# Second-branch output projection moved to seven-product block pairs, with its operands and the merged activations re-placed in SBUF

A Trainium2 kernel in Tile, reviewed for correctness before it was run.

## The reference

~~~python
import math
import jax, jax.numpy as jnp
from jax import lax
import numpy as np
D_MODEL = 1024
BATCH = 1
SEQ = 1024
DEPTH = 1
GLA_HEADS = 4
GLA_DK = D_MODEL // 2
GLA_DV = D_MODEL
GLA_HK = GLA_DK // GLA_HEADS
GLA_HV = GLA_DV // GLA_HEADS
GLA_RANK = 16
GLA_TAU = 16.0
GLA_CHUNK = 64
SB_HEADS = 8
SB_WIDTH = D_MODEL
SB_HD = SB_WIDTH // SB_HEADS
SB_BLOCK = 128
N_BRANCH = 2
EPS = 1e-6
SPLIT_SIZES = [GLA_DK, GLA_DK, GLA_DV, GLA_DV, GLA_RANK,
               SB_WIDTH, SB_WIDTH, SB_WIDTH, SB_WIDTH, N_BRANCH * D_MODEL]
SPLIT_IDX = [int(v) for v in np.cumsum(SPLIT_SIZES)[:-1]]
IN_COLS = int(sum(SPLIT_SIZES))
kernel_name = "gla_stickbreaking_gated_hybrid"
def rmsnorm(x, g):
    xf = x.astype(jnp.float32)
    y = xf * lax.rsqrt(jnp.mean(xf * xf, axis=-1, keepdims=True) + EPS)
    return y.astype(x.dtype) * g
def gla_chunked(q, k, v, log_a):
    B, T, H, dk = q.shape
    dv = v.shape[-1]
    C = GLA_CHUNK
    n = T // C
    def to_chunks(a):
        return a.reshape(B, n, C, H, a.shape[-1]).transpose(0, 3, 1, 2, 4).astype(jnp.float32)
    qc, kc, vc, la = to_chunks(q), to_chunks(k), to_chunks(v), to_chunks(log_a)
    bcum = jnp.cumsum(la, axis=3)
    b_last = bcum[:, :, :, -1:, :]
    qe = qc * jnp.exp(bcum) * (dk ** -0.5)
    ke = kc * jnp.exp(-bcum)
    kd = kc * jnp.exp(b_last - bcum)
    mask = jnp.tril(jnp.ones((C, C), jnp.float32))
    attn = jnp.einsum('bhnid,bhnjd->bhnij', qe, ke) * mask
    o_intra = jnp.einsum('bhnij,bhnjv->bhniv', attn, vc)
    def step(S, inp):
        q_i, k_i, v_i, d_i = inp
        o = jnp.einsum('bhid,bhdv->bhiv', q_i, S)
        S = d_i[..., None] * S + jnp.einsum('bhjd,bhjv->bhdv', k_i, v_i)
        return S, o
    xs = (jnp.moveaxis(qe, 2, 0), jnp.moveaxis(kd, 2, 0), jnp.moveaxis(vc, 2, 0),
          jnp.moveaxis(jnp.exp(b_last[:, :, :, 0, :]), 2, 0))
    S0 = jnp.zeros((B, H, dk, dv), jnp.float32)
    _, o_inter = lax.scan(step, S0, xs)
    o = o_intra + jnp.moveaxis(o_inter, 0, 2)
    return o.transpose(0, 2, 3, 1, 4).reshape(B, T, H, dv)
def stick_breaking(q, k, v):
    B, T, H, d = q.shape
    qh = q.transpose(0, 2, 1, 3)
    kh = k.transpose(0, 2, 1, 3)
    vh = v.transpose(0, 2, 1, 3)
    scale = 1.0 / math.sqrt(d)
    outs = []
    for i in range(T // SB_BLOCK):
        L = (i + 1) * SB_BLOCK
        qb = qh[:, :, i * SB_BLOCK:L]
        z = jnp.einsum('bhqd,bhkd->bhqk', qb, kh[:, :, :L]).astype(jnp.float32) * scale
        tpos = i * SB_BLOCK + jnp.arange(SB_BLOCK)[:, None]
        spos = jnp.arange(L)[None, :]
        causal = spos < tpos
        log1m = jnp.where(causal, jax.nn.log_sigmoid(-z), 0.0)
        between = lax.cumsum(log1m, axis=3, reverse=True) - log1m
        A = jnp.where(causal, jnp.exp(jax.nn.log_sigmoid(z) + between), 0.0)
        outs.append(jnp.einsum('bhqk,bhkd->bhqd', A.astype(vh.dtype), vh[:, :, :L]))
    o = jnp.concatenate(outs, axis=2)
    return o.transpose(0, 2, 1, 3)
def setup_inputs(seed: int = 0) -> dict:
    key = jax.random.key(seed)
    ks = jax.random.split(key, 12)
    f = jnp.float32
    x = jax.random.normal(ks[0], (BATCH, SEQ, D_MODEL), f)
    norm_g = 1.0 + 0.02 * jax.random.normal(ks[1], (D_MODEL,), f)
    w_in = jax.random.normal(ks[2], (D_MODEL, IN_COLS), f) * D_MODEL ** -0.5
    w_dec_up = jax.random.normal(ks[3], (GLA_RANK, GLA_DK), f) * GLA_RANK ** -0.5
    b_dec = 0.1 * jax.random.normal(ks[4], (GLA_DK,), f)
    gla_norm_g = 1.0 + 0.02 * jax.random.normal(ks[5], (GLA_HV,), f)
    w_pa = jax.random.normal(ks[6], (GLA_DV, D_MODEL), f) * GLA_DV ** -0.5
    w_pb = jax.random.normal(ks[7], (SB_WIDTH, D_MODEL), f) * SB_WIDTH ** -0.5
    b_gate = 0.01 * jax.random.normal(ks[8], (N_BRANCH * D_MODEL,), f)
    w_o = jax.random.normal(ks[9], (D_MODEL, D_MODEL), f) * D_MODEL ** -0.5
    final_g = 1.0 + 0.02 * jax.random.normal(ks[10], (D_MODEL,), f)
    return {"x": x, "norm_g": norm_g, "w_in": w_in, "w_dec_up": w_dec_up, "b_dec": b_dec,
            "gla_norm_g": gla_norm_g, "w_pa": w_pa, "w_pb": w_pb, "b_gate": b_gate,
            "w_o": w_o, "final_g": final_g}
def reference(x, norm_g, w_in, w_dec_up, b_dec, gla_norm_g, w_pa, w_pb, b_gate, w_o, final_g):
    B, T, _ = x.shape
    for _layer in range(DEPTH):
        h = rmsnorm(x, norm_g)
        proj = h @ w_in
        (g_q, g_k, g_v, g_gate, g_rank,
         s_q, s_k, s_v, s_gate, m_logits) = jnp.split(proj, SPLIT_IDX, axis=-1)
        log_a = jax.nn.log_sigmoid((g_rank @ w_dec_up + b_dec).astype(jnp.float32)) / GLA_TAU
        o_gla = gla_chunked(g_q.reshape(B, T, GLA_HEADS, GLA_HK),
                            g_k.reshape(B, T, GLA_HEADS, GLA_HK),
                            g_v.reshape(B, T, GLA_HEADS, GLA_HV),
                            log_a.reshape(B, T, GLA_HEADS, GLA_HK)).astype(x.dtype)
        o_gla = rmsnorm(o_gla, gla_norm_g).reshape(B, T, GLA_DV) * jax.nn.silu(g_gate)
        y_a = o_gla @ w_pa
        o_sb = stick_breaking(s_q.reshape(B, T, SB_HEADS, SB_HD),
                              s_k.reshape(B, T, SB_HEADS, SB_HD),
                              s_v.reshape(B, T, SB_HEADS, SB_HD))
        o_sb = o_sb.reshape(B, T, SB_WIDTH) * jax.nn.silu(s_gate)
        y_b = o_sb @ w_pb
        gates = jax.nn.sigmoid(m_logits + b_gate).reshape(B, T, N_BRANCH, D_MODEL)
        merged = gates[:, :, 0] * y_a + gates[:, :, 1] * y_b
        x = x + merged @ w_o
    return rmsnorm(x, final_g)
_drawn_inputs = setup_inputs
def setup_inputs(seed=0):
    import zlib
    import numpy as np
    out = dict(_drawn_inputs(seed))
    spreads = {}
    factors = {'norm_g': 3.724, 'b_dec': 4.247, 'gla_norm_g': 23.771, 'b_gate': 27.805, 'final_g': 8.518}
    for name, (base, spread) in spreads.items():
        noise = np.random.default_rng([zlib.crc32(name.encode()), seed]).standard_normal(out[name].shape)
        drawn = base * np.exp(spread * noise) if base else spread * noise
        out[name] = __import__('jax').numpy.asarray(drawn.astype(out[name].dtype))
    for name, factor in factors.items():
        out[name] = (out[name] * factor).astype(out[name].dtype)
    return out
~~~

## The kernel before

This version passed the check below.

Parts that the change does not touch are left out, as marked.

~~~python
import math
from contextlib import ExitStack
import concourse.bass as bass
import concourse.tile as tile
from concourse import mybir
from concourse._compat import with_exitstack
from concourse.masks import make_identity
F32 = mybir.dt.float32
F32R = mybir.dt.float32r
AF = mybir.ActivationFunctionType
ALU = mybir.AluOpType
PSUM = bass.MemoryType.PSUM
P = 128
T = 1024
D = 1024
KB = D // P
NT = T // P
HALF = 512
EPS = 1e-6
GLA_H = 4
SB_H = 8
DV = 256
CH = 64
NCH = T // CH
TAU = 16.0
RANK = 16
C_GQ, C_GK, C_GV, C_GG, C_GR = 0, 512, 1024, 2048, 3072
C_SQ, C_SK, C_SV, C_SG, C_MA, C_MB = 3088, 4112, 5136, 6160, 7184, 8208
SB_PLAN = [(0, 0), (0, 0), (0, 0), (0, 1), (0, 0), (0, 0), (1, 0), (0, 1)]
BANKS = {"pp": 3, "z": 2}
WARM = (13, 10)
EDGE = 224
SCRATCH = 1024
class Line:
    def __init__(self, items):
        self.items = list(items)
    def run(self, n=None):
        while self.items and (n is None or n > 0 or not self.items[0][1]):
            f, unit = self.items.pop(0)
            f()
            if unit and n is not None:
                n -= 1
class Pairs:
    def __init__(self, jobs):
        self.jobs = [j() for j in jobs]
        self.at = 0
        for j in self.jobs[:2]:
            j["load"]()
        for s in range(3):
            self.jobs[0]["split"][s]()
    def run(self, n=None):
        while self.at < 7 * len(self.jobs) and (n is None or n > 0):
            i, u = divmod(self.at, 7)
            nxt = self.jobs[i + 1] if i + 1 < len(self.jobs) else None
            if u == 0:
                self.jobs[i]["split"][3]()
            elif nxt and u in (2, 4, 6):
                nxt["split"][u // 2 - 1]()
            if u == 1 and i + 2 < len(self.jobs):
                self.jobs[i + 2]["load"]()
            self.jobs[i]["unit"](u)
            self.at += 1
            if n is not None:
                n -= 1
@with_exitstack
def hybrid_layer(ctx: ExitStack, tc: tile.TileContext, x, norm_g, w_in, w_up, b_dec,
                 gla_g, w_pa, w_pb, b_gate, w_o, final_g, out):
    nc = tc.nc
    x2 = x[0]
    o2 = out[0]
    inv_sqrt = 1.0 / math.sqrt(P)
    edge = ctx.enter_context(tc.tile_pool(name="edge", bufs=1, side="right"))
    edge.tile([P, EDGE // 4], F32, tag="edge", name="edge")
    const = ctx.enter_context(tc.tile_pool(name="const", bufs=1))
    dram = ctx.enter_context(tc.tile_pool(name="dram", bufs=1, space=bass.MemoryType.DRAM))
    ps = ctx.enter_context(tc.tile_pool(name="ps", bufs=2, space=PSUM))
    sw = ctx.enter_context(tc.tile_pool(name="sw", bufs=3, reuse_waits="tile"))
    ev = ctx.enter_context(tc.tile_pool(name="ev", bufs=5, reuse_waits="tile"))
    hp = ctx.enter_context(tc.tile_pool(name="hp", bufs=1, side="right", reuse_waits="tile"))
    def dram_set(nm, count, shape, dt=F32):
        return [dram.tile(shape, dt, tag=f"{nm}{i}", name=f"d_{nm}{i}") for i in range(count)]
    d_q, d_k = (dram_set(nm, SB_H, [P, 2, T]) for nm in "qk")
    d_v = dram_set("v", SB_H, [P, NT, 2, P])
    d_sg = dram_set("sg", SB_H, [P, T])
    d_osb = dram_set("osb", SB_H, [P, T])
    d_gq, d_gk, d_e1, d_e2 = (dram_set(nm, GLA_H, [P, T]) for nm in ("gq", "gk", "e1", "e2"))
    d_gv = dram_set("gv", GLA_H, [P, NT, 2, DV])
    d_gg = dram_set("gg", GLA_H, [P, 2, T])
    d_ogl = dram_set("ogl", GLA_H, [P, 2, T])
    d_ga, d_gb, d_ma = (dram_set(nm, KB, [P, T]) for nm in ("ga", "gb", "ma"))
    d_a21 = dram_set("a21", 2, [P, 4, HALF])
    ident = const.tile([P, P], F32, tag="ident", name="ident")
    make_identity(nc, ident)
    warm = ps.tile([P, HALF], F32, tag="av", name="warm", bufs=1)
# ... lines 95 to 98 left out
    nhalf = const.tile([P, 1], F32, tag="nhalf", name="nhalf")
    nc.gpsimd.memset(nhalf, -0.5)
    vcol = const.tile([P, 22], F32, tag="vcol", name="vcol")
    def load_cols(vrow):
# ... lines 103 to 105 left out
        pt = ps.tile([P, HALF], F32, tag="tr", name="vcol_ps")
        nc.tensor.transpose(pt[:, 0:22], vrow, ident[0:22, 0:22])
        nc.vector.tensor_copy(vcol, pt[:, 0:22])
    def split(src, hi, lo, eng=nc.vector):
        nc.scalar.activation(hi, src, AF.Copy)
        eng.tensor_sub(lo, src, hi.bitcast(F32))
    def half(n):
        return slice(n * HALF, (n + 1) * HALF)
    def raw_tile():
        return sw.tile([P, KB, DV], F32, tag="raw", name="raw", bufs=2)
    def w_tile(s):
        return sw.tile([P, KB, P], F32R, tag="w" + s, name="w" + s)
    def load_w(w, c0, eng=nc.vector):
        raw = raw_tile()[:, :, 0:P]
        nc.sync.dma_start(raw, w[:, c0:c0 + P].rearrange("(k p) c -> p k c", p=P))
        hi, lo = w_tile("h"), w_tile("l")
        split(raw, hi, lo, eng)
        return hi, lo
    def load_w256(w, c0):
        raw = raw_tile()
        nc.sync.dma_start(raw, w[:, c0:c0 + DV].rearrange("(k p) c -> p k c", p=P))
        res = []
        for i in range(2):
            hi, lo = (w_tile(s).rearrange("p k c -> p (k c)").rearrange("p (k c) -> p k c", c=DV) for s in "hl")
            split(raw[:, 4 * i:4 * i + 4], hi, lo)
            res.append((hi, lo))
        return res
    def proj_t(w, quads, n, tag="pp"):
        whi, wlo = w
        pt = ps.tile([P, HALF], F32, tag=tag, name=tag, bufs=BANKS[tag])
        for kb in range(KB):
            q = quads[n, kb % 2]
            h_, l_ = q[0][:, kb // 2], q[1][:, kb // 2]
            nc.tensor.matmul(pt, whi[:, kb], h_, start=kb == 0, stop=False)
            nc.tensor.matmul(pt, whi[:, kb], l_, start=False, stop=False)
            nc.tensor.matmul(pt, wlo[:, kb], h_, start=False, stop=kb == KB - 1)
        return pt
    def proj_n(ws, quads, tb, n=DV):
        pt = ps.tile([P, HALF], F32, tag="pp", name="pp", bufs=3)
        cs = slice(tb % 4 * P, (tb % 4 + 1) * P)
        for kb in range(KB):
            q = quads[tb // 4, kb % 2]
            h_, l_ = q[0][:, kb // 2, cs], q[1][:, kb // 2, cs]
            whi, wlo = ws(kb)
            nc.tensor.matmul(pt[:, 0:n], h_, whi, start=kb == 0, stop=False)
            nc.tensor.matmul(pt[:, 0:n], h_, wlo, start=False, stop=False)
            nc.tensor.matmul(pt[:, 0:n], l_, whi, start=False, stop=kb == KB - 1)
        return pt[:, 0:n]
    def rows_of(ws):
        return lambda kb: (ws[kb // 4][0][:, kb % 4], ws[kb // 4][1][:, kb % 4])
    def rstd_of(ssq, inv_n, r):
        nc.vector.tensor_scalar(r, ssq, inv_n, EPS, op0=ALU.mult, op1=ALU.add)
        nc.gpsimd.tensor_tensor(r, r, nhalf, op=ALU.pow)
    def pair_job(w, c0, evict):
        t = {}
        def load():
            raw = raw_tile()
            nc.sync.dma_start(raw, w[:, c0:c0 + DV].rearrange("(k p) c -> p k c", p=P))
            b = raw.rearrange("p (j two) (e c) -> p two e j c", two=2, c=P)
            tt = sw.tile([P, 4, 4, P], F32, tag="tt", name="tt", bufs=1)
            t2, t1, t3, t4 = (tt[:, i] for i in range(4))
            nc.gpsimd.tensor_sub(t1, b[:, 0, 1], b[:, 0, 0])
            nc.gpsimd.tensor_sub(t2, b[:, 1, 1], t1)
            nc.gpsimd.tensor_sub(t3, b[:, 1, 1], b[:, 0, 1])
            nc.gpsimd.tensor_sub(t4, b[:, 1, 0], t2)
            t["b"], t["tt"] = b, tt
        def two(nm, src):
            hi, lo = (w_tile(s).rearrange("p k c -> p (k c)").rearrange("p (e j c) -> p e j c", e=2, c=P)
                      for s in "hl")
            split(src, hi, lo)
            for e in range(2):
                t[nm[e]] = (hi[:, e], lo[:, e])
        def b22():
            hi, lo = (sw.tile([P, 4, P], F32R, tag="d" + s, name="d" + s, bufs=1) for s in "hl")
            split(t["b"][:, 1, 1], hi, lo)
            t["B22"] = hi, lo
        splits = [lambda: two(("B11", "B21"), t["b"][:, :, 0]), lambda: two(("T2", "T1"), t["tt"][:, 0:2]),
                  b22, lambda: two(("T3", "T4"), t["tt"][:, 2:4])]
        def product(bank, b, a, first=False):
            if first:
                t[bank] = ps.tile([P, HALF], F32, tag="pp", name="pp", bufs=3)
            pt, (bh, bl), (ah, al) = t[bank], t[b], comb[a]
            for j in range(4):
                nc.tensor.matmul(pt, bh[:, j], ah[:, j], start=first and j == 0, stop=False, skip_group_check=True)
                nc.tensor.matmul(pt, bh[:, j], al[:, j], start=False, stop=False, skip_group_check=True)
                nc.tensor.matmul(pt, bl[:, j], ah[:, j], start=False, stop=j == 3, skip_group_check=True)
        def keep(nm, bank):
            t[nm] = ev.tile([P, HALF], F32, tag="f", name="f")
            nc.scalar.activation(t[nm], t[bank], AF.Copy)
        def unit(u):
            if u == 0:
                product("x", "B11", "A11", first=True)
                keep("s1", "x")
            elif u == 1:
                product("y", "B21", "A12", first=True)
                evict(0, 0, t["y"], t["s1"])
            elif u == 2:
                product("x", "T2", "S2")
                keep("s2", "x")
            elif u == 3:
                product("z", "T1", "S1", first=True)
                keep("s5", "z")
            elif u == 4:
                product("x", "T3", "S3")
                evict(1, 1, t["x"], t["s5"])
            elif u == 5:
                product("z", "B22", "S4")
                evict(1, 0, t["z"], t["s2"])
            else:
                product("x", "T4", "A22")
                evict(0, 1, t["x"], None)
        return lambda: {"load": load, "split": splits, "unit": unit}
    def total(bank, add):
        if add is None:
            return bank
        nc.vector.tensor_add(add, bank, add)
        return add
    def stage():
        return ev.tile([P, 2, HALF], F32R, tag="o", name="o", bufs=3)
    def quarter(pool, nm, tag):
        return tuple(pool.tile([P, 4, HALF], F32R, tag=tag + s, name=nm + s, bufs=1) for s in "hl")
    SIDE = {(0, 0): "a11", (0, 1): "a12", (1, 1): "a22"}
    def quads_in(last_pool, nm):
        q = {k: quarter(hp, nm + tag, tag) for k, tag in SIDE.items()}
        q[1, 0] = quarter(last_pool, nm + "a21", "a21")
        return q
    s_ctx = ExitStack()
    sp = s_ctx.enter_context(tc.tile_pool(name="sp", bufs=1, side="right", reuse_waits="tile"))
    SLOTS = ["s2h", "s2l", "s1h", "s1l", "s3h", "s3l", "s4h", "s4l"]
    def slot(i, shape, name, dt=F32):
        n = math.prod(shape[1:])
        return (sp.tile([P, 4, HALF], dt, tag=SLOTS[i], name=name, bufs=1)
                .rearrange("p a b -> p (a b)")[0:shape[0], 0:n])
    a21_ctx = ExitStack()
    a21p = a21_ctx.enter_context(tc.tile_pool(name="a21p", bufs=1, side="right", reuse_waits="tile"))
    hq = quads_in(a21p, "h")
    comb = {"A11": hq[0, 0], "A12": hq[0, 1], "A22": hq[1, 1]}
    rcode = const.tile([P, NT, RANK], F32, tag="rcode", name="rcode")
    VR = DV + RANK
    vst = {}
    def store_v(key, i, tb):
        st = vst.pop((key, tb // 2)) if tb % 2 else None
        if st is not None:
            for e in range(2):
                nc.sync.dma_start(d_v[2 * i + e][:, tb - 1:tb + 1], st[:, :, :, e * P:(e + 1) * P].bitcast(F32))
    def v_stage(key, tb):
        if tb % 2 == 0:
            vst[key, tb // 2] = (stage().rearrange("p a b -> p (a b)")
                                 .rearrange("p (t s c) -> p t s c", t=2, s=2))
        return vst[key, tb // 2][:, tb % 2]
    with tc.tile_pool(name="p0", bufs=3, reuse_waits="tile") as p0:
        gb = p0.tile([P, D], F32, tag="gb", name="gb", bufs=1)
# ... lines 258 to 265 left out
        def load_vr(i):
            raw = raw_tile().rearrange("p a b -> p (a b)")[:, 0:4 * VR].rearrange("p (k c) -> p k c", c=VR)
            hi, lo = (slot(4 + 2 * i + s, [P, 4 * VR], "vw", F32R).rearrange("p (k c) -> p k c", c=VR)
                      for s in range(2))
            rows = w_in[4 * i * P:(4 * i + 4) * P, :]
            nc.sync.dma_start(raw[:, :, 0:DV], rows[:, C_SV:C_SV + DV].rearrange("(k p) c -> p k c", p=P))
            nc.sync.dma_start(raw[:, :, DV:VR], rows[:, C_GR:C_GR + RANK].rearrange("(k p) c -> p k c", p=P))
            return raw, hi, lo
        xss, rs = {}, {}
        def norm_a(tb):
            ssq = p0.tile([P, 1], F32, tag="ssq", name="ssq")
            xs = xss[tb] = p0.tile([P, D], F32, tag="xs", name="xs")
            nc.scalar.activation(xs, xts[tb], AF.Square, accum_out=ssq)
            r = rs[tb] = p0.tile([P, 1], F32, tag="r", name="r")
            rstd_of(ssq, 1.0 / D, r)
        def norm_b(tb):
            nc.vector.scalar_tensor_tensor(xss[tb], xts.pop(tb), rs.pop(tb), gb,
                                           op0=ALU.mult, op1=ALU.mult)
        ws0 = [load_vr(0), load_vr(1)]
        for tb in range(1, NT):
            load_x(tb)
        def first_v(tb):
            pt = proj_n(rows_of(ws0), hq, tb, VR)
            st = v_stage(0, tb)
            split(pt[:, 0:DV], st[:, 0], st[:, 1])
            store_v(0, 0, tb)
            nc.vector.tensor_copy(rcode[:, tb], pt[:, DV:VR])
        def turn_x(tb):
            xs = xss.pop(tb).rearrange("p (j two c) -> p two j c", two=2, c=P)
            for g in range(2):
                pt = ps.tile([P, HALF], F32, tag="tr", name="tr")
# ... lines 297 to 319 left out
        load_cols(p0.tile([22, P], F32, tag="vrow", name="vrow", bufs=1))
    v_ctx = ExitStack()
    vw = v_ctx.enter_context(tc.tile_pool(name="vw", bufs=2, reuse_waits="tile"))
    vws, vraw = {}, {}
    def v_load(c0, key):
        vraw[key] = raw_tile()
        nc.sync.dma_start(vraw[key], w_in[:, c0:c0 + DV].rearrange("(k p) c -> p k c", p=P))
    def v_split(key, i):
        hi, lo = ((vw.tile([P, 4, DV], F32R, tag="v" + s, name="v" + s) if i else
# ... lines 329 to 341 left out
    ebl = const.tile([P, GLA_H, NCH], F32, tag="ebl", name="ebl")
# ... lines 343 to 365 left out
    U = [u2[h // 2][:, h % 2 * T:(h % 2 + 1) * T] for h in range(GLA_H)]
    E = [e2[h // 2][:, h % 2 * T:(h % 2 + 1) * T] for h in range(GLA_H)]
    def stack(dst, src, rows):
        for r0, part in zip((0, 32, 64), rows):
            if part == "h":
# ... lines 371 to 373 left out
    def code(n):
        if n == 0:
            stack(wst, wup, "hlh")
        pt = ps.tile([P, HALF], F32, tag="tr", name="tr")
# ... lines 378 to 380 left out
    def logit(h):
        for n in range(2):
            pt = ps.tile([P, HALF], F32, tag="tr", name="tr")
# ... lines 384 to 388 left out
    def decay_b(h):
        nc.scalar.activation(E[h], E[h], AF.Ln, bias=1.0)
        nc.vector.scalar_tensor_tensor(E[h], U[h], 0.0, E[h], op0=ALU.min, op1=ALU.subtract)
    def decay_c(h):
        nc.vector.tensor_tensor_scan(U[h], rmask, E[h], 0.0, op0=ALU.mult, op1=ALU.add)
    def decay_d(h):
        nc.scalar.activation(E[h], U[h], AF.Exp, scale=1.0 / TAU)
# ... lines 396 to 401 left out
    def fresh(nm):
        f[nm] = ev.tile([P, HALF], F32, tag="f", name="f")
        return f[nm]
    def whole(nm, q, j):
        return lambda: nc.gpsimd.tensor_add(fresh(nm), q[0][:, j].bitcast(F32), q[1][:, j].bitcast(F32))
    def sum2(nm, a, b, op=ALU.subtract):
        return lambda: nc.gpsimd.tensor_tensor(fresh(nm), f[a], f[b], op=op)
    def part(nm, j):
        def go():
            if nm not in comb:
                comb[nm] = quarter(sp, nm, nm.lower())
            split(f[nm], comb[nm][0][:, j], comb[nm][1][:, j])
        return go
    line = [[] for _ in range(36)]
    for j in range(4):
        ops = [whole("a21", hq[1, 0], j), whole("a22", hq[1, 1], j), sum2("S1", "a21", "a22", ALU.add),
               whole("a11", hq[0, 0], j), sum2("S3", "a11", "a21"), sum2("S2", "S1", "a11"),
               whole("a12", hq[0, 1], j), sum2("S4", "a12", "S2")]
        for i, op in enumerate(ops):
            line[8 * j + i].append(op)
        for i, nm in ((2, "S1"), (4, "S3"), (5, "S2"), (7, "S4")):
            line[8 * j + i + 3].insert(0, part(nm, j))
    manual = ExitStack()
    manual.enter_context(tc.manual_schedule(engines={mybir.EngineType.Activation, mybir.EngineType.DVE}))
    for a in range(2):
        v_split(vjobs[0][0], a)
    st.run(1)
    for i, s in enumerate("hl"):
        nc.sync.dma_start(d_a21[i], hq[1, 0][i].bitcast(F32))
    for fn, hs in ((code, ((0,), (1,))), (logit, ((0, 1), (2, 3))), (decay_a, ((0, 1), (2, 3))),
                   (decay_b, ((0,), (1,), (2,), (3,))), (decay_c, ((0,), (1,), (2,), (3,))),
                   (decay_d, ((0,), (1,), (2,), (3,))), (decay_e, ((0, 1, 2, 3),))):
        for group in hs:
            for h in group:
                fn(h)
            st.run(1)
    for ops in line:
        for op in ops:
            op()
        st.run(1)
    manual.close()
    def qk_pair(c0, i, dst):
        def evict(J, n, bank, add):
            v = total(bank, add)
            o = stage()
            split(v, o[:, 0], o[:, 1])
            nc.sync.dma_start(dst[2 * i + J][:, :, half(n)], o.bitcast(F32))
        return pair_job(w_in, c0 + i * DV, evict)
    def gqk_pair(c0, i, scale, d_e, dst):
        def evict(J, n, bank, add):
            h = 2 * i + J
            e = ev.tile([P, HALF], F32, tag="f", name="f")
            nc.sync.dma_start(e, d_e[h][:, half(n)])
            nc.vector.scalar_tensor_tensor(e, total(bank, add), scale, e, op0=ALU.mult, op1=ALU.mult)
            nc.sync.dma_start(dst[h][:, half(n)], e)
        return pair_job(w_in, c0 + i * DV, evict)
    def silu(v, dst):
        o = stage().bitcast(F32)
        nc.scalar.activation(o[:, 0], v, AF.Sigmoid)
        nc.vector.tensor_mul(o[:, 1], v, o[:, 0])
        nc.sync.dma_start(dst, o[:, 1])
    def gg_pair(h):
        return pair_job(w_in, C_GG + h * DV,
                        lambda J, n, bank, add: silu(total(bank, add), d_gg[h][:, J, half(n)]))
    def merge_pair(c0, i, b0, dst):
        def evict(J, n, bank, add):
            eb = 2 * i + J
            o = stage().bitcast(F32)
            nc.scalar.activation(o[:, 0], total(bank, add), AF.Sigmoid, bias=vcol[:, b0 + eb:b0 + eb + 1])
            nc.sync.dma_start(dst[eb][:, half(n)], o[:, 0])
        return pair_job(w_in, c0 + i * DV, evict)
    def gla_qk(i):
        return [gqk_pair(C_GQ, i, inv_sqrt, d_e1, d_gq), gqk_pair(C_GK, i, 1.0, d_e2, d_gk)]
    st.run()
    v_ctx.close()
    a21_ctx.close()
    pairs = Pairs(gla_qk(0) + [gg_pair(0), merge_pair(C_MA, 0, 0, d_ga), gg_pair(1)] + gla_qk(1) +
                  [gg_pair(2), gg_pair(3)] +
                  [f for i in range(4) for f in (qk_pair(C_SQ, i, d_q), qk_pair(C_SK, i, d_k))] +
                  [merge_pair(C_MA, i, 0, d_ga) for i in range(1, 4)] +
                  [merge_pair(C_MB, i, 8, d_gb) for i in range(4)])
    pairs.run(24)
    gl_ctx = ExitStack()
    gv = gl_ctx.enter_context(tc.tile_pool(name="gv", bufs=2, reuse_waits="tile"))
    tri = gv.tile([P, P], F32, tag="tri", name="tri", bufs=1)
    nc.gpsimd.memset(tri, 1.0)
    nc.gpsimd.affine_select(tri, tri, pattern=[[1, P]], compare_op=ALU.is_ge, fill=0.0,
                            base=0, channel_multiplier=-1)
    am = [gv.tile([P, P], F32, tag=f"am{i}", name=f"am{i}", bufs=1) for i in range(2)]
    for a in am:
        nc.gpsimd.memset(a[CH:P, 0:CH], 0.0)
    gh, ghalf, gblk = {}, {}, {}
    steps = [(h, b) for h in range(GLA_H) for b in range(NT)]
    def split2(src, shape, tag, bufs=2):
        hi = gv.tile(shape, F32R, tag=tag + "h", name=tag + "h", bufs=bufs)
        lo = gv.tile(shape, F32R, tag=tag + "l", name=tag + "l", bufs=bufs)
        split(src, hi, lo)
        return hi, lo
    def gl_head(h):
        ends = ebl[:, h].rearrange("p (b two) -> p b two", two=2)
        fac = gv.tile([P, 3, NT, 2], F32, tag="fac", name="fac")
# ... lines 503 to 508 left out
    def gl_half(h, m):
        if m == 0:
            gl_head(h)
        qe, q2, ke = (gv.tile([P, HALF], F32, tag=t, name=t) for t in ("qe", "q2", "ke"))
        nc.sync.dma_start(qe, d_gq[h][:, half(m)])
        nc.sync.dma_start(ke, d_gk[h][:, half(m)])
        nc.gpsimd.tensor_mul(ch3(q2), ch3(qe),
                             gh[h]["fac"][:, 1, 4 * m:4 * m + 4].rearrange("p b two -> p (b two)")
                             .unsqueeze(2).to_broadcast([P, 8, CH]))
        ghalf[h, m] = {"qe": qe, "q2": q2, "ke": ke}
    def gl_load(h, b):
        v = gv.tile([P, 2, DV], F32R, tag="v", name="v", bufs=3)
        nc.sync.dma_start(v.bitcast(F32), d_gv[h][:, b])
        g = gv.tile([P, 2, P], F32, tag="g", name="g", bufs=3)
        nc.sync.dma_start(g, d_gg[h][:, :, b * P:(b + 1) * P])
        gblk[h, b] = {"v": (v[:, 0], v[:, 1]), "g": g}
    def gl_local(h, b):
# ... lines 526 to 529 left out
        pa = ps.tile([P, HALF], F32, tag="z", name="pa")
        nc.tensor.matmul(pa[0:CH, 0:P], q["ke"][:, c:c + CH], q["q2"][:, ts], start=True, stop=True)
        nc.tensor.matmul(pa[CH:P, CH:P], q["ke"][:, c + CH:c + P], q["qe"][:, c + CH:c + P],
                         start=True, stop=True)
        nc.vector.tensor_mul(a[0:CH, 0:CH], pa[0:CH, 0:CH], tri[0:CH, 0:CH])
        nc.vector.tensor_mul(a[:, CH:P], pa[:, CH:P], tri[:, CH:P])
        t["am"] = split2(a, [P, P], "as")
        if b:
            t["qs"] = split2(q["q2"][:, ts], [P, P], "qs")
        if b + 1 < NT:
            k2 = gv.tile([P, 2, CH], F32, tag="k2", name="k2", bufs=1)
            nc.vector.tensor_mul(k2, ch3(q["ke"][:, ts]),
                                 fac[:, 0, b].unsqueeze(2).to_broadcast([P, 2, CH]))
            pt = ps.tile([P, HALF], F32, tag="tr", name="tr")
# ... lines 544 to 549 left out
    def gl_out(h, b):
        t, st_ = gblk[h, b], gh[h]
        if b + 1 < NT:
            pu = ps.tile([P, HALF], F32, tag="z", name="pu")
            mm3(pu[:, 0:DV], t["kn"], t["v"])
        po = ps.tile([P, HALF], F32, tag="av", name="po", bufs=1)
# ... lines 556 to 558 left out
        if b == 0:
            S = st_["S"] = gv.tile([P, DV], F32, tag="S", name="S", bufs=1)
            nc.vector.tensor_copy(S, pu[:, 0:DV])
        elif b + 1 < NT:
            S = st_["S"]
            nc.vector.scalar_tensor_tensor(S, S, st_["fac"][:, 2, b, 0:1], pu[:, 0:DV],
                                           op0=ALU.mult, op1=ALU.add)
        if b + 1 < NT:
            st_["Ss"] = split2(S, [P, DV], "Ss", 1)
        on = t["on"] = gv.tile([P, DV], F32, tag="on", name="on", bufs=1)
        ssq = gv.tile([P, 1], F32, tag="ssq", name="ssq")
        nc.scalar.activation(on, po[:, 0:DV], AF.Square, accum_out=ssq)
        r = gv.tile([P, 1], F32, tag="r", name="r")
        rstd_of(ssq, 1.0 / DV, r)
        nc.vector.tensor_scalar(on, po[:, 0:DV], r, None, op0=ALU.mult)
    def gl_gate(h, b):
        t = gblk.pop((h, b))
        pt = ps.tile([P, HALF], F32, tag="tr", name="tr")
        for j in range(2):
# ... lines 578 to 606 left out
    sl = sl_ctx.enter_context(tc.tile_pool(name="sl", bufs=2, reuse_waits="tile"))
    qts, kts, vts = {}, {}, {}
    def load_head(h):
        kts[h] = sl.tile([P, 2, T], F32R, tag="k", name="k")
        nc.sync.dma_start(kts[h].bitcast(F32), d_k[h])
        vts[h] = sl.tile([P, NT, 2, P], F32R, tag="v", name="v")
        nc.sync.dma_start(vts[h].bitcast(F32), d_v[h])
    def load_q(h, i):
        qts[h, i] = sl.tile([P, 2, P], F32R, tag="q", name="q", bufs=3)
# ... lines 616 to 622 left out
    a21b = ctx.enter_context(tc.tile_pool(name="a21b", bufs=1, side="right", reuse_waits="tile"))
# ... lines 624 to 626 left out
    sb = sr_ctx.enter_context(tc.tile_pool(name="sb", bufs=2, side="right", reuse_waits="tile"))
    bets = {}
    ebuf = [sb.tile([P, T + 64], F32, tag=f"eb{i}", name=f"eb{i}", bufs=1) for i in range(2)]
    m1 = sb.tile([P, P], F32, tag="m1", name="m1", bufs=1)
# ... lines 631 to 635 left out
    bets["first"] = sb.tile([P, T], F32, tag="be", name="be")
    abuf = [tuple(sb.tile([P, KB - 2 * i, 2 * P], F32R, tag=f"at{s}{i}", name=f"at{s}{i}", bufs=1)
# ... lines 638 to 641 left out
    def scores(h, i):
        q, k = qts.pop((h, i)), kts[h]
        L = (i + 1) * P
# ... lines 645 to 647 left out
        if be is None:
            be = sb.tile([P, T], F32, tag="be", name="be")
# ... lines 650 to 652 left out
        for pc in reversed(range(npc)):
            zt = ps.tile([P, HALF], F32, tag="z", name="z")
# ... lines 655 to 664 left out
        if i:
            rest = om[:, off:T - P][:, ::-1]
            nc.vector.tensor_tensor_scan(rest, rest, rest, om[:, T - P:T - P + 1],
                                         op0=ALU.mult, op1=ALU.min)
        nc.gpsimd.affine_select(be[:, T - P:T], be[:, T - P:T], pattern=[[-1, P]],
                                compare_op=ALU.is_gt, fill=0.0, base=0,
                                channel_multiplier=1)
        nc.vector.tensor_mul(be[:, off:T], be[:, off:T], om[:, off + 1:T + 1])
    def turn(h, i):
        be = bets.pop((h, i))
        ath, atl = abuf[(i // 2 + 1) % 2]
        qc = slice((i % 2) * P, (i % 2 + 1) * P)
        s0 = 1 - i % 2
        nb = i + 1
        for b0 in range(0, nb, 4):
            bn = min(4, nb - b0)
            pt = ps.tile([P, HALF], F32, tag="tr", name="tr")
# ... lines 682 to 684 left out
            ss = slice(s0 + b0, s0 + b0 + bn)
            split(pt[:, 0:bn * P].rearrange("p (a b) -> p a b", a=bn),
                  ath[:, ss, qc], atl[:, ss, qc])
    def values(h, m):
# ... lines 689 to 691 left out
        gate = ev.tile([P, HALF], F32, tag="f", name="f")[:, 0:DV]
        nc.sync.dma_start(gate, d_sg[h][:, gs])
        pav = ps.tile([P, HALF], F32, tag="av", name="av", bufs=1)
# ... lines 695 to 700 left out
        nc.vector.tensor_mul(gate, pav[:, 0:DV], gate)
        nc.sync.dma_start(d_osb[h][:, gs], gate)
    raws = {}
    def reload_dma(srcs, key, ns=(0, 1)):
        raw = raws[key] = raw_tile().rearrange("p a b -> p (a b)")[:, 0:2 * len(ns) * HALF].rearrange(
            "p (e t) -> p e t", e=2)
        for e, s in enumerate(srcs):
            nc.sync.dma_start(raw[:, e], s[:, ns[0] * HALF:(ns[-1] + 1) * HALF])
    def reload_split(quads, key, j, ns=(0, 1)):
        raw = raws.pop(key)
        for i, n in enumerate(ns):
            for e in range(2):
                q = quads[n, e]
                split(raw[:, e, half(i)], q[0][:, j], q[1][:, j])
    ws = {}
    def load(w, c0, key):
        return (lambda: ws.__setitem__(key, load_w(w, c0)), False)
    def unit(key, quads, n, fn):
        return (lambda: fn(proj_t(ws[key], quads, n)), True)
    def ma_half(pt, eb, n):
        o = stage().bitcast(F32)
        nc.sync.dma_start(o[:, 0], d_ga[eb][:, half(n)])
        nc.vector.tensor_mul(o[:, 1], pt, o[:, 0])
        nc.sync.dma_start(d_ma[eb][:, half(n)], o[:, 1])
    oq = {}
    def gate_load(h):
        return load(w_in, C_SG + h * P, ("g", h))
    def gate(h, n):
        return unit(("g", h), hq, n, lambda pt: silu(pt, d_sg[h][:, half(n)]))
    def pa_load(eb):
        return load(w_pa, eb * P, ("a", eb))
    def pa(eb, n):
        return unit(("a", eb), oq, n, lambda pt: ma_half(pt, eb, n))
    def o_dma(n, j):
        return (lambda: reload_dma((d_ogl[j][:, 0], d_ogl[j][:, 1]), ("o", n, j), (n,)), False)
    def o_split(n, j):
        def go():
            for e in range(2):
                if (n, e) not in oq:
                    nm = f"a{n + 1}{e + 1}"
                    oq[n, e] = quarter(a21b if nm == "a21" else hp, "o" + nm, nm)
            reload_split(oq, ("o", n, j), j, (n,))
        return (go, False)
    line = [gate_load(0), gate_load(1)]
    for h in range(5):
        line += [gate_load(h + 2), gate(h, 0), gate(h, 1)]
    line += [gate(5, 0), gate_load(7), gate(6, 0), o_dma(0, 0), gate(7, 0), o_dma(0, 1), o_split(0, 0), gate(5, 1),
             o_dma(0, 2), o_split(0, 1), o_dma(0, 3), gate(6, 1), o_split(0, 2), pa_load(0), o_split(0, 3), pa_load(1),
             gate(7, 1), o_dma(1, 0), pa_load(2), pa(0, 0), o_dma(1, 1), o_split(1, 0), o_dma(1, 2), pa(1, 0),
             o_split(1, 1), o_dma(1, 3), pa(2, 0), o_split(1, 2), o_split(1, 3)]
    for eb in range(KB):
        line += ([pa(eb, 0)] if eb > 2 else []) + [pa(eb, 1)] + ([pa_load(eb + 3)] if eb + 3 < KB else [])
    st = Line(line)
    st.run(2)
    scores(0, 0)
    for s, (h, i) in enumerate(steps):
        if s + 2 < len(steps):
            load_q(*steps[s + 2])
        if i == 1 and h + 1 < SB_H:
            load_head(h + 1)
        if s + 1 < len(steps):
            scores(*steps[s + 1])
        st.run(SB_PLAN[i][0])
        turn(h, i)
        st.run(SB_PLAN[i][1])
        if i % 2:
            values(h, i // 2)
    sl_ctx.close()
    sr_ctx.close()
    pq = ctx.enter_context(tc.tile_pool(name="pq", bufs=1, reuse_waits="tile"))
    pb_ctx = ExitStack()
    pb = pb_ctx.enter_context(tc.tile_pool(name="pb", bufs=1, side="right", reuse_waits="tile"))
    bq = {k: quarter(pb, "b", f"b{k[0]}{k[1]}") for k in hq}
    def b_dma(j):
        reload_dma((d_osb[2 * j], d_osb[2 * j + 1]), j)
    mq = {}
    def pb_load(eb):
        return load(w_pb, eb * P, ("b", eb))
    def pb_unit(eb, n):
        return unit(("b", eb), bq, n, lambda pt: m_half(pt, eb, n))
    b_dma(0)
    b_dma(1)
    st.run(1)
    reload_split(bq, 0, 0)
    b_dma(2)
    st.run(1)
    reload_split(bq, 1, 1)
    b_dma(3)
    st.run(1)
    reload_split(bq, 2, 2)
    pb_load(0)[0]()
    st.run(1)
    reload_split(bq, 3, 3)
    pb_load(1)[0]()
    st.run()
    mq.update(quads_in(a21b, "m"))
    def m_half(pt, eb, n):
        o = stage().bitcast(F32)
        nc.sync.dma_start(o[:, 0], d_gb[eb][:, half(n)])
        nc.sync.dma_start(o[:, 1], d_ma[eb][:, half(n)])
        nc.vector.tensor_mul(o[:, 0], pt, o[:, 0])
        nc.vector.tensor_add(o[:, 0], o[:, 0], o[:, 1])
        q = mq[n, eb % 2]
        split(o[:, 0], q[0][:, eb // 2], q[1][:, eb // 2])
    line = []
    for eb in range(KB):
        line += ([pb_load(eb + 2)] if eb + 2 < KB else []) + [pb_unit(eb, 0), pb_unit(eb, 1)]
    Line(line).run()
    wsA = rows_of(load_w256(w_o, 0))
    fg = pq.tile([P, D], F32, tag="fg", name="fg", bufs=1)
    nc.sync.dma_start(fg, final_g.partition_broadcast(P))
    xA = pq.tile([P, NT, DV], F32, tag="xA", name="xA", bufs=1)
    nc.sync.dma_start(xA, x2[:, 0:DV].rearrange("(b p) c -> p b c", p=P))
    ssq = pq.tile([P, NT, 3], F32, tag="ssq", name="ssq", bufs=1)
    pb_ctx.close()
    po = ctx.enter_context(tc.tile_pool(name="po", bufs=2, side="right", reuse_waits="tile"))
    wB = [[po.tile([P, D - DV], F32R, tag=f"wo{s}{k}", name=f"wo{s}{k}", bufs=1) for k in range(KB)]
          for s in "hl"]
    ygA = po.tile([P, NT, DV], F32, tag="ygA", name="ygA", bufs=1)
    for kb in range(KB):
        raw = raw_tile().rearrange("p a b -> p (a b)")[:, 0:D - DV]
        nc.sync.dma_start(raw, w_o[kb * P:(kb + 1) * P, DV:D])
        split(raw, wB[0][kb], wB[1][kb])
    def finish(tb, k, c0, pt, y, yg):
        n = y.shape[-1]
        nc.vector.tensor_add(y, pt, y)
        junk = ps.tile([P, HALF], F32, tag="tr", name="junk")
        nc.scalar.activation(junk[:, 0:n], y, AF.Square, accum_out=ssq[:, tb, k:k + 1])
        nc.vector.tensor_mul(yg, y, fg[:, c0:c0 + n])
    for tb in range(NT):
        finish(tb, 0, 0, proj_n(wsA, mq, tb), xA[:, tb], ygA[:, tb])
    for tb in range(NT):
        ts = slice(tb * P, (tb + 1) * P)
        y = po.tile([P, D - DV], F32, tag="y", name="y")
        nc.sync.dma_start(y, x2[ts, DV:D])
        yg = po.tile([P, D], F32, tag="yg", name="yg")
        nc.gpsimd.tensor_copy(yg[:, 0:DV], ygA[:, tb])
        for k, (c0, n) in ((1, (DV, HALF)), (2, (DV + HALF, DV))):
            a = c0 - DV
            pt = proj_n(lambda kb: (wB[0][kb][:, a:a + n], wB[1][kb][:, a:a + n]), mq, tb, n)
            finish(tb, k, c0, pt, y[:, a:a + n], yg[:, c0:c0 + n])
        pre = po.tile([P, 1], F32, tag="pre", name="pre")
        nc.vector.tensor_scalar(pre, ssq[:, tb, 0:1], ssq[:, tb, 1:2], D * EPS, op0=ALU.add, op1=ALU.add)
        r = po.tile([P, 1], F32, tag="r", name="r")
        nc.vector.tensor_scalar(r, ssq[:, tb, 2:3], pre, 1.0 / D, op0=ALU.add, op1=ALU.mult)
        nc.gpsimd.tensor_tensor(r, r, nhalf, op=ALU.pow)
        cut = 640
        nc.vector.tensor_scalar(yg[:, 0:cut], yg[:, 0:cut], r, None, op0=ALU.mult)
        nc.sync.dma_start(o2[ts, 0:cut], yg[:, 0:cut])
        nc.scalar.activation(yg[:, cut:D], yg[:, cut:D], AF.Copy, scale=r)
        nc.scalar.dma_start(o2[ts, cut:D], yg[:, cut:D])
_INS = ["x", "norm_g", "w_in", "w_dec_up", "b_dec", "gla_norm_g", "w_pa", "w_pb", "b_gate",
        "w_o", "final_g"]
def kernel(**inputs):
# ... lines 855 to 859 left out
    for name in _INS:
        a = np.ascontiguousarray(inputs[name])
        arrays[f"in_{name}_dram"] = a
        args.append(nc.dram_tensor(f"in_{name}_dram", a.shape, mybir.dt.from_np(a.dtype),
                                   kind="ExternalInput").ap())
    args.append(nc.dram_tensor("out_0_dram", (1, T, D), F32, kind="ExternalOutput").ap())
# ... lines 866 to 870 left out
~~~

## The change

The projection of the stick-breaking output through `w_pb` used to run as plain three-term matmuls per column block. It now uses the same seven-product Winograd pair job that already serves the input projections, which saves one product in eight. The operand sums S1 to S4 are formed on GpSimd from the reloaded `d_osb` halves and interleaved with the last `w_pa` units. The merged activations go into the quarter tiles that fall free, and one pair's result is parked in DRAM until S2's place is free.

~~~diff
--- before.py
+++ after.py
@@ -43,10 +43,11 @@
 class Pairs:
     def __init__(self, jobs):
         self.jobs = [j() for j in jobs]
         self.at = 0
-        for j in self.jobs[:2]:
-            j["load"]()
+    def load(self, i):
+        self.jobs[i]["load"]()
+    def start(self):
         for s in range(3):
             self.jobs[0]["split"][s]()
     def run(self, n=None):
         while self.at < 7 * len(self.jobs) and (n is None or n > 0):
@@ -129,24 +130,26 @@
             hi, lo = (w_tile(s).rearrange("p k c -> p (k c)").rearrange("p (k c) -> p k c", c=DV) for s in "hl")
             split(raw[:, 4 * i:4 * i + 4], hi, lo)
             res.append((hi, lo))
         return res
+    def block(quads, n, kb):
+        if callable(quads):
+            return quads(n, kb)
+        return tuple(a[:, kb // 2] for a in quads[n, kb % 2])
     def proj_t(w, quads, n, tag="pp"):
         whi, wlo = w
         pt = ps.tile([P, HALF], F32, tag=tag, name=tag, bufs=BANKS[tag])
         for kb in range(KB):
-            q = quads[n, kb % 2]
-            h_, l_ = q[0][:, kb // 2], q[1][:, kb // 2]
+            h_, l_ = block(quads, n, kb)
             nc.tensor.matmul(pt, whi[:, kb], h_, start=kb == 0, stop=False)
             nc.tensor.matmul(pt, whi[:, kb], l_, start=False, stop=False)
             nc.tensor.matmul(pt, wlo[:, kb], h_, start=False, stop=kb == KB - 1)
         return pt
     def proj_n(ws, quads, tb, n=DV):
         pt = ps.tile([P, HALF], F32, tag="pp", name="pp", bufs=3)
         cs = slice(tb % 4 * P, (tb % 4 + 1) * P)
         for kb in range(KB):
-            q = quads[tb // 4, kb % 2]
-            h_, l_ = q[0][:, kb // 2, cs], q[1][:, kb // 2, cs]
+            h_, l_ = (a[:, cs] for a in block(quads, tb // 4, kb))
             whi, wlo = ws(kb)
             nc.tensor.matmul(pt[:, 0:n], h_, whi, start=kb == 0, stop=False)
             nc.tensor.matmul(pt[:, 0:n], h_, wlo, start=False, stop=False)
             nc.tensor.matmul(pt[:, 0:n], l_, whi, start=False, stop=kb == KB - 1)
@@ -155,10 +158,11 @@
         return lambda kb: (ws[kb // 4][0][:, kb % 4], ws[kb // 4][1][:, kb % 4])
     def rstd_of(ssq, inv_n, r):
         nc.vector.tensor_scalar(r, ssq, inv_n, EPS, op0=ALU.mult, op1=ALU.add)
         nc.gpsimd.tensor_tensor(r, r, nhalf, op=ALU.pow)
-    def pair_job(w, c0, evict):
+    def pair_job(w, c0, evict, ops=None, before=None):
         t = {}
+        ops = comb if ops is None else ops
         def load():
             raw = raw_tile()
             nc.sync.dma_start(raw, w[:, c0:c0 + DV].rearrange("(k p) c -> p k c", p=P))
             b = raw.rearrange("p (j two) (e c) -> p two e j c", two=2, c=P)
@@ -183,17 +187,19 @@
                   b22, lambda: two(("T3", "T4"), t["tt"][:, 2:4])]
         def product(bank, b, a, first=False):
             if first:
                 t[bank] = ps.tile([P, HALF], F32, tag="pp", name="pp", bufs=3)
-            pt, (bh, bl), (ah, al) = t[bank], t[b], comb[a]
+            pt, (bh, bl), (ah, al) = t[bank], t[b], ops[a]
             for j in range(4):
                 nc.tensor.matmul(pt, bh[:, j], ah[:, j], start=first and j == 0, stop=False, skip_group_check=True)
                 nc.tensor.matmul(pt, bh[:, j], al[:, j], start=False, stop=False, skip_group_check=True)
                 nc.tensor.matmul(pt, bl[:, j], ah[:, j], start=False, stop=j == 3, skip_group_check=True)
         def keep(nm, bank):
             t[nm] = ev.tile([P, HALF], F32, tag="f", name="f")
             nc.scalar.activation(t[nm], t[bank], AF.Copy)
         def unit(u):
+            if before:
+                before(u)
             if u == 0:
                 product("x", "B11", "A11", first=True)
                 keep("s1", "x")
             elif u == 1:
@@ -479,8 +485,11 @@
                   [gg_pair(2), gg_pair(3)] +
                   [f for i in range(4) for f in (qk_pair(C_SQ, i, d_q), qk_pair(C_SK, i, d_k))] +
                   [merge_pair(C_MA, i, 0, d_ga) for i in range(1, 4)] +
                   [merge_pair(C_MB, i, 8, d_gb) for i in range(4)])
+    pairs.load(0)
+    pairs.load(1)
+    pairs.start()
     pairs.run(24)
     gl_ctx = ExitStack()
     gv = gl_ctx.enter_context(tc.tile_pool(name="gv", bufs=2, reuse_waits="tile"))
     tri = gv.tile([P, P], F32, tag="tri", name="tri", bufs=1)
@@ -747,10 +756,11 @@
     line += [gate(5, 0), gate_load(7), gate(6, 0), o_dma(0, 0), gate(7, 0), o_dma(0, 1), o_split(0, 0), gate(5, 1),
              o_dma(0, 2), o_split(0, 1), o_dma(0, 3), gate(6, 1), o_split(0, 2), pa_load(0), o_split(0, 3), pa_load(1),
              gate(7, 1), o_dma(1, 0), pa_load(2), pa(0, 0), o_dma(1, 1), o_split(1, 0), o_dma(1, 2), pa(1, 0),
              o_split(1, 1), o_dma(1, 3), pa(2, 0), o_split(1, 2), o_split(1, 3)]
-    for eb in range(KB):
+    for eb in range(5):
         line += ([pa(eb, 0)] if eb > 2 else []) + [pa(eb, 1)] + ([pa_load(eb + 3)] if eb + 3 < KB else [])
+    line += [pa(eb, n) for n in range(2) for eb in (5, 6, 7)]
     st = Line(line)
     st.run(2)
     scores(0, 0)
     for s, (h, i) in enumerate(steps):
@@ -766,54 +776,92 @@
         if i % 2:
             values(h, i // 2)
     sl_ctx.close()
     sr_ctx.close()
-    pq = ctx.enter_context(tc.tile_pool(name="pq", bufs=1, reuse_waits="tile"))
     pb_ctx = ExitStack()
     pb = pb_ctx.enter_context(tc.tile_pool(name="pb", bufs=1, side="right", reuse_waits="tile"))
-    bq = {k: quarter(pb, "b", f"b{k[0]}{k[1]}") for k in hq}
+    bop = {nm: quarter(pb, "b" + nm, "b" + nm) for nm in ("A11", "A22", "S1", "S3", "S4")}
+    braw, bf = {}, {}
     def b_dma(j):
-        reload_dma((d_osb[2 * j], d_osb[2 * j + 1]), j)
-    mq = {}
-    def pb_load(eb):
-        return load(w_pb, eb * P, ("b", eb))
-    def pb_unit(eb, n):
-        return unit(("b", eb), bq, n, lambda pt: m_half(pt, eb, n))
+        braw[j] = raw_tile().rearrange("p a b -> p (a b)").rearrange("p (e n t) -> p n e t", e=2, n=2)
+        for e in range(2):
+            nc.sync.dma_start(braw[j][:, :, e], d_osb[2 * j + e].rearrange("p (n t) -> p n t", n=2))
+    def b_sums(j):
+        a = braw[j]
+        for nm, x1, x2_, op in (("S1", a[:, 1, 0], a[:, 1, 1], ALU.add), ("S3", a[:, 0, 0], a[:, 1, 0], ALU.subtract),
+                                ("S2", "S1", a[:, 0, 0], ALU.subtract), ("S4", a[:, 0, 1], "S2", ALU.subtract)):
+            x1, x2_ = (bf[j, v] if isinstance(v, str) else v for v in (x1, x2_))
+            bf[j, nm] = ev.tile([P, HALF], F32, tag="f", name="f")
+            nc.gpsimd.tensor_tensor(bf[j, nm], x1, x2_, op=op)
+    def b_parts(j, nms):
+        a = braw[j]
+        for nm in nms:
+            src = {"A11": a[:, 0, 0], "A12": a[:, 0, 1], "A22": a[:, 1, 1]}.get(nm)
+            split(bf[j, nm] if src is None else src, bop[nm][0][:, j], bop[nm][1][:, j])
+    M, pre = {}, {}
+    PLACE = {0: (a21b, "a21"), 1: (hp, "a22"), 2: (hp, "a11"), 3: (hp, "a12")}
+    d_m = dram.tile([P, 2, 4, HALF], F32, tag="dm", name="d_m")
+    def m_tile(j):
+        if j not in M:
+            M[j] = quarter(PLACE[j][0], f"m{j}", PLACE[j][1])
+        return M[j]
+    def m_pair(i):
+        def before(u):
+            if i == 3 and u == 3:
+                for s in range(2):
+                    nc.sync.dma_start(m_tile(2)[s].bitcast(F32), d_m[:, 1 - s])
+            if u in (0, 2, 3, 4):
+                J, n = {0: (0, 0), 2: (1, 1), 3: (1, 0), 4: (0, 1)}[u]
+                o = pre[J, n] = stage().bitcast(F32)
+                nc.sync.dma_start(o[:, 0], d_gb[2 * i + J][:, half(n)])
+                nc.sync.dma_start(o[:, 1], d_ma[2 * i + J][:, half(n)])
+        def evict(J, n, bank, add):
+            o = pre.pop((J, n))
+            nc.vector.tensor_mul(o[:, 0], total(bank, add), o[:, 0])
+            nc.gpsimd.tensor_add(o[:, 0], o[:, 0], o[:, 1])
+            if i == 2:
+                split(o[:, 0], o[:, 1].bitcast(F32R), o[:, 0].bitcast(F32R))
+                nc.sync.dma_start(d_m[:, :, 2 * n + J], o)
+            else:
+                hi, lo = m_tile(i)
+                split(o[:, 0], hi[:, 2 * n + J], lo[:, 2 * n + J])
+        return pair_job(w_pb, i * DV, evict, bop, before)
+    pairs = Pairs([m_pair(i) for i in range(4)])
+    early = ("A11", "A22", "S1", "S3", "S4")
     b_dma(0)
     b_dma(1)
+    b_sums(0)
     st.run(1)
-    reload_split(bq, 0, 0)
-    b_dma(2)
+    b_parts(0, early)
+    b_sums(1)
     st.run(1)
-    reload_split(bq, 1, 1)
-    b_dma(3)
+    b_parts(1, early)
     st.run(1)
-    reload_split(bq, 2, 2)
-    pb_load(0)[0]()
+    bop["S2"], bop["A12"] = quarter(hp, "bS2", "a11"), quarter(hp, "bA12", "a12")
+    for j in range(2):
+        b_parts(j, ("A12", "S2"))
+        b_dma(j + 2)
+    b_sums(2)
     st.run(1)
-    reload_split(bq, 3, 3)
-    pb_load(1)[0]()
+    b_parts(2, ("A12", "S2") + early)
+    pairs.load(0)
+    b_sums(3)
+    st.run(1)
+    pairs.start()
+    b_parts(3, ("A11", "A12", "S2", "S1", "S3", "S4", "A22"))
+    pairs.load(1)
     st.run()
-    mq.update(quads_in(a21b, "m"))
-    def m_half(pt, eb, n):
-        o = stage().bitcast(F32)
-        nc.sync.dma_start(o[:, 0], d_gb[eb][:, half(n)])
-        nc.sync.dma_start(o[:, 1], d_ma[eb][:, half(n)])
-        nc.vector.tensor_mul(o[:, 0], pt, o[:, 0])
-        nc.vector.tensor_add(o[:, 0], o[:, 0], o[:, 1])
-        q = mq[n, eb % 2]
-        split(o[:, 0], q[0][:, eb // 2], q[1][:, eb // 2])
-    line = []
-    for eb in range(KB):
-        line += ([pb_load(eb + 2)] if eb + 2 < KB else []) + [pb_unit(eb, 0), pb_unit(eb, 1)]
-    Line(line).run()
+    pairs.run(7 * 3 + 4)
     wsA = rows_of(load_w256(w_o, 0))
+    pairs.run()
+    mq = lambda n, kb: tuple(a[:, 2 * n + kb % 2] for a in M[kb // 2])
+    pb_ctx.close()
+    pq = ctx.enter_context(tc.tile_pool(name="pq", bufs=1, reuse_waits="tile"))
     fg = pq.tile([P, D], F32, tag="fg", name="fg", bufs=1)
     nc.sync.dma_start(fg, final_g.partition_broadcast(P))
     xA = pq.tile([P, NT, DV], F32, tag="xA", name="xA", bufs=1)
     nc.sync.dma_start(xA, x2[:, 0:DV].rearrange("(b p) c -> p b c", p=P))
     ssq = pq.tile([P, NT, 3], F32, tag="ssq", name="ssq", bufs=1)
-    pb_ctx.close()
     po = ctx.enter_context(tc.tile_pool(name="po", bufs=2, side="right", reuse_waits="tile"))
     wB = [[po.tile([P, D - DV], F32R, tag=f"wo{s}{k}", name=f"wo{s}{k}", bufs=1) for k in range(KB)]
           for s in "hl"]
     ygA = po.tile([P, NT, DV], F32, tag="ygA", name="ygA", bufs=1)
~~~

## The check

The check is the build for the chip, then a run in the instruction-level simulator with its race detector on. The run must end, and the outputs must be finite and agree with the reference within bounds. The ways it can end:

A. it passes
B. a data race: two accesses to the same memory (SBUF, PSUM or DRAM) that nothing orders, a PSUM bank conflict among them
C. a semaphore race: a wait that different increments can meet, or an increment or clear that is not ordered with a wait and can change what the wait sees
D. deadlock or hang: instructions wait on each other for ever, whether the build finds the cycle, the simulator stops, or the run times out
E. NaN or inf turns up in an output or on the way
F. wrong values: finite, but they differ from the reference by more than the check allows
G. a read of memory that was never written or still holds another tile's data, or an access out of bounds
H. the build refuses the kernel: no space, an operand or instruction that the hardware rules do not allow, or a check of the builder such as low-precision accumulation
I. the chip stops the program with an error

## The review, before the run

**Refactor of existing users.** `Pairs` no longer loads in its constructor, but `pairs.load(0)`, `pairs.load(1)`, `pairs.start()` follow in the old order. `block()` returns the old slices for dict operands. `ops` falls back to `comb`. Safe.

**Algebra.** With a[:, n, e], A21 is `a[:, 1, 0]`. S1=A21+A22, S3=A11−A21, S2=S1−A11 and S4=A12−S2 match the earlier `line`. Parity e is head 2j+e, which matches the `(j two)` row split of `w_pb`. Evictions fall at u1 (0,0), u4 (1,1), u5 (1,0) and u6 (0,1). `before` opens those keys at u0, u2, u3 and u4, so each `pre.pop` finds its entry.

**Remaining `st` units.** The line has 16 gate and 16 `pa` units. `st.run(2)` plus 3 per head over 8 heads runs 26, leaving pa(5..7,0) and then pa(5..7,1). Three `st.run(1)` calls finish the n=0 units before `bop["S2"]` and `bop["A12"]` take a11/a12, where `oq[0,*]` lived. `oq[1,*]` sits in a21/a22 until pa(7,1), which precedes m0 and m1.

**Merged tiles.** m3 replaces A12 in a12. A12's last read is job 3 u1, and the evict of that unit depends on that product. m2 replaces S2, last read at job 3 u2; its DMA is issued in `before(3)`. `d_m` gets all four `2 * n + J` columns in job 2, with lo in plane 0 and hi in plane 1. The reload uses `1 - s`, so hi and lo return correctly. `mq` indexes `2 * n + kb % 2` in `M[kb // 2]`, which is consistent.

**In-place split at i == 2.** hi goes into `o[:, 1]` after the GpSimd add has read it, then lo overwrites `o[:, 0]` elementwise. Tile sees both hazards.

**Slots.**
- raw (2): b0, b1, b2, b3, pair 0, pair 1. Each predecessor's last read precedes the next load in code.
- f (5): S2(0) outlives the first batch. With the four sums of j=1 that makes exactly five. Keeps s1, s2, s5 fit later.
- o (3): at u4 the tiles (1,1), (1,0), (0,1) are live, exactly three; (0,0) went at u1.
- wh/wl (3): job 0's first two splits take the slots of pa 5 and 6, both finished. `wsA` after 25 units takes those of B11/B21 and T2/T1, dead after u1 and u3; T3/T4 keeps the third.
- pp (3): x, y, z as before.

**Possible deadlock.** `tt` has one slot. Job 3's subtractions are coded at job 1 u1, before job 2's `split[3]` releases it. The new `nc.gpsimd.tensor_add` of job 1's evictions stands behind them in code. A blocked first write does not hold other ready GpSimd work, so the adds can be placed first. Nothing the release needs depends on the blocked write. The old `Pairs` already loaded job 1 before job 0's last split.

**Space.** pb grows from 64 to 80 KiB per partition, but pq (about 12 KiB) now opens after it closes. Besides the common pools, the pb phase holds 80 KiB. The final phase, unchanged, holds pq 12 plus po about 70 (48 for wB, 8 ygA, 6 y, 8 yg). That larger total already built. pq may now overlie old pb bytes; Tile orders this through the pool release.

**Initialisation.** All seven operands are written for j=0..3: early plus (A12, S2) for 0 and 1, full lists for 2 and 3. `d_ma` is complete before job 0, since `st.run()` precedes `pairs.run`.

**Hardware rules.** GpSimd touches only SBUF: `bank` is read by VectorE in `total` or `tensor_mul`, in line with the Trainium skill's PSUM page. DMA into F32R tiles through an F32 view is already done for `kts`.

**Numerics.** One Winograd level with hi/lo operands is already used for q and k. The extra error should stay near fp32 level.

**Least trusted place.** The GpSimd ordering around `tt`, together with the exactly full f and o tags.

A 86%, B 2%, C 1%, D 4%, E 1%, F 3%, G 1%, H 2%, I 0%.

Forecast: A.

## The result

The version passed the check. It also gave the right result on a Trainium2 chip.

## An earlier try

An earlier version of this change deadlocked:

~~~text
DeadlockException: Deadlock detected!
Tile o_11381 (needed by I-11382, InstActivation from kernel.py::111) is waiting for a slot of tag 'o' (without tag= or offset=, a tile's tag is its name) of pool 'ev' (bufs=3); all of that tag's slots are held by o_11324, o_11341, o_11363.
Tile pp_11689 (needed by I-11690, InstMatmult from kernel.py::153) is waiting for a slot of tag 'pp' (without tag= or offset=, a tile's tag is its name) of pool 'ps' (bufs=3); all of that tag's slots are held by pp_11433, pp_11631, pp_11660.
Tile y_12005 (needed by I-12006, InstDMACopy from kernel.py::884) is waiting for a slot of tag 'y' (without tag= or offset=, a tile's tag is its name) of pool 'po' (bufs=2); all of that tag's slots are held by y_11863, y_11934.
If the tiles on a line above must be live at the same time, raise bufs= for their tag or give some of them another tag.
  line 915, in kernel: with tile.TileContext(nc) as tc:
~~~

From that version to this one:

~~~diff
--- before.py
+++ after.py
@@ -802,32 +802,31 @@
     d_m = dram.tile([P, 2, 4, HALF], F32, tag="dm", name="d_m")
     def m_tile(j):
         if j not in M:
             M[j] = quarter(PLACE[j][0], f"m{j}", PLACE[j][1])
         return M[j]
     def m_pair(i):
         def before(u):
             if i == 3 and u == 3:
                 for s in range(2):
-                    nc.sync.dma_start(m_tile(2)[s].bitcast(F32), d_m[:, s])
+                    nc.sync.dma_start(m_tile(2)[s].bitcast(F32), d_m[:, 1 - s])
             if u in (0, 2, 3, 4):
                 J, n = {0: (0, 0), 2: (1, 1), 3: (1, 0), 4: (0, 1)}[u]
                 o = pre[J, n] = stage().bitcast(F32)
                 nc.sync.dma_start(o[:, 0], d_gb[2 * i + J][:, half(n)])
                 nc.sync.dma_start(o[:, 1], d_ma[2 * i + J][:, half(n)])
         def evict(J, n, bank, add):
             o = pre.pop((J, n))
             nc.vector.tensor_mul(o[:, 0], total(bank, add), o[:, 0])
             nc.gpsimd.tensor_add(o[:, 0], o[:, 0], o[:, 1])
             if i == 2:
-                m = stage()
-                split(o[:, 0], m[:, 0], m[:, 1])
-                nc.sync.dma_start(d_m[:, :, 2 * n + J], m.bitcast(F32))
+                split(o[:, 0], o[:, 1].bitcast(F32R), o[:, 0].bitcast(F32R))
+                nc.sync.dma_start(d_m[:, :, 2 * n + J], o)
             else:
                 hi, lo = m_tile(i)
                 split(o[:, 0], hi[:, 2 * n + J], lo[:, 2 * n + J])
         return pair_job(w_pb, i * DV, evict, bop, before)
     pairs = Pairs([m_pair(i) for i in range(4)])
     early = ("A11", "A22", "S1", "S3", "S4")
     b_dma(0)
     b_dma(1)
     b_sums(0)
~~~

## Which parts matter

Each of these was run through the same check:

- the change without its part at lines 770 to 815 (from `pq = ctx.enter_context(tc.tile_pool(name="pq", bufs=1, reuse_waits="ti`) of the kernel before: passed the check

## Why

**The o tag, which the earlier try decides.** `stage()` has three slots. In a job, `before` opens (0,0) at u0, (1,1) at u2, (1,0) at u3 and (0,1) at u4. The first is finished at u1, so at u4 exactly three tiles are live.

The earlier try took one more tile in each eviction of job i == 2, `m = stage()`. The tool's numbers fit that place, if every tile and every instruction takes one number:
- From (1,1) to (1,0): the tile, two DMAs, twelve matmuls and a kept tile with its activation make 17, which leads from o_11324 to o_11341.
- From (1,0) to (0,1): u3 makes 18 and the next job's split at u4 makes 4, which leads to o_11363.
- From (0,1) to `m`: the tile, two DMAs, twelve matmuls, the bank sum, the multiply and the GpSimd add make 18, which leads to o_11381.

In code order the three holders come first and the waiter `m` comes fourth. The last reads of (1,1) are in the split that writes `m`. The other two are read last at u5 and u6, by splits into further `m` tiles, which stand behind this one in the tag. No slot can come free.

The pp and y lines are later in code. By the same count pp_11433 is job 3's bank "x". Its last read multiplies into an o tile that stands behind `m`.

The final version takes no fourth tile: `split(o[:, 0], o[:, 1].bitcast(F32R), o[:, 0].bitcast(F32R))`. The GpSimd add has consumed plane 1 before hi lands there. The subtraction then overwrites plane 0 element for element.

**Plane order.** That split leaves lo in plane 0 and hi in plane 1, so the reload became `d_m[:, 1 - s]`. With the old `s`, hi and lo would change places, and `proj_n` would drop hi·wlo and add lo·wlo. That slip was not run.

**Place of the merged tiles.** S2 lies in a11 and is last read at u2 of job 3; the reload into a11 is coded at u3. A12 lies in a12 and is last read at u1 of job 3; m3 is first written by that unit's eviction. m0 and m1 take a21 and a22, which `oq` uses until pa(7,1), and `st.run()` comes before `pairs.run(7 * 3 + 4)`. Had job 2 written a11 directly, its evictions would have waited for a read in job 3. That was not run.

**The reordered line.** 26 of 32 units run before the head loop (2) and inside it (24), so three `st.run(1)` calls finish pa(5..7, 0). Only then do S2 and A12 take a11 and a12 from `oq[0, *]`. Without the reordering, some n = 0 unit would still need those tiles after three calls. That was not run with the new projection.

**GpSimd and tt.** Job i+2's subtractions are coded at u1 of job i and wait for `split[3]` of job i+1. The eviction adds of job i follow them on the same engine. They may be placed ahead, since what is blocked is the writes into the new tt tile, and that release does not depend on those writes. The earlier try's message shows no waiter on tt or f, though it reached job 2.

**Parts.** With lines 770 to 815 left as before, the rest passed. So the split of `Pairs`, `block()` and the reordered line hold with the old projection too. The run does not test the new projection piece by piece, and the margin of the numerical bounds is not shown.

## On a chip

The chip run also gave the right result, but neither run shows how the hi/lo rounding stands against the bounds, nor any speed. The DRAM round trip through `d_m` needs the store's completion wait before the load: the Trainium skill's page on DMA bandwidth and descriptors says that the queue alone does not order them, and one good run does not cover every timing. The round trip itself is in the code.

## The review in hindsight

The forecast was right. The step that decided it was the slot count: "at u4 the tiles (1,1), (1,0), (0,1) are live, exactly three; (0,0) went at u1." The earlier try confirms that count: one more o tile at this very place deadlocked the build. The review also named "the exactly full f and o tags" in its line on the least trusted place.

The plane check was done properly as well: "The reload uses `1 - s`, so hi and lo return correctly." The tt argument rested on the rule that other ready work may be placed ahead of a blocked first write; the pass is consistent with it, but the run does not show the order that was used.

One thing could have been sharper. The in-place split was treated as a hazard question only, and not tied to the o count: it is what keeps that count at three. Saying so would have shown that the full tag was deliberate.

## What to carry to other kernels

When loads for later units are opened early, count the live tiles of the tag at the unit where most are open, and include any temporary that the consumer takes. A temporary from a tag whose slots are all held by tiles that can be released only after a write into that temporary, or into a later tile of the same tag, is a deadlock. Writing the result back into the consumed tile removes the need for it, but then check that each plane has been read for the last time before it is overwritten, which plane holds which part, and that every reader uses the new order.
